# A change to a kernel

A Trainium2 kernel in Tile. Each change is traced through the code before it is run; then its result is given, and at the end why.

## The inputs

From the reference program:

~~~python
D_MODEL = 1024
BATCH = 1
SEQ = 512
DEPTH = 1
CHUNK = 64
HEAD_DIM = 64
N_HEADS_A = 8
N_HEADS_B = 8
WIDTH_A = N_HEADS_A * HEAD_DIM
WIDTH_B = N_HEADS_B * HEAD_DIM
LEFT_CHUNKS = 8
BAND = (LEFT_CHUNKS + 1) * CHUNK
MAX_REL = 128
N_REL = 2 * MAX_REL + 1
SB_BLOCK = 128
N_EXPERTS = 16
N_GROUPS = 4
EXPERTS_PER_GROUP = N_EXPERTS // N_GROUPS
TOP_K = 2
D_EXPERT = 512
ALPHA = (2 * DEPTH) ** 0.25
BETA_INIT = (8 * DEPTH) ** -0.25
LN_EPS = 1e-5
SPLIT_A = 3 * WIDTH_A
SPLIT_B = SPLIT_A + 3 * WIDTH_B
PROJ_COLS = SPLIT_B + 2 * D_MODEL
kernel_name = "hybrid_chunked_relpos_stickbreaking_grouped_moe_deepnorm"
_drawn_inputs = setup_inputs
def setup_inputs(seed: int = 0) -> dict:
    key = jax.random.key(seed)
    ks = jax.random.split(key, 16)
    f32 = jnp.float32
    col_scale = np.ones((PROJ_COLS,), np.float32)
    col_scale[2 * WIDTH_A:3 * WIDTH_A] = BETA_INIT
    col_scale[SPLIT_A + 2 * WIDTH_B:SPLIT_B] = BETA_INIT
    x = jax.random.normal(ks[0], (BATCH, SEQ, D_MODEL), f32)
    w_in = jax.random.normal(ks[1], (DEPTH, D_MODEL, PROJ_COLS), f32) * D_MODEL ** -0.5 * jnp.asarray(col_scale)
    rel_bias = jax.random.normal(ks[2], (DEPTH, N_HEADS_A, N_REL), f32) * 0.1
    w_up_a = jax.random.normal(ks[3], (DEPTH, WIDTH_A, D_MODEL), f32) * WIDTH_A ** -0.5 * BETA_INIT
    w_up_b = jax.random.normal(ks[4], (DEPTH, WIDTH_B, D_MODEL), f32) * WIDTH_B ** -0.5 * BETA_INIT
    w_out = jax.random.normal(ks[5], (DEPTH, D_MODEL, D_MODEL), f32) * D_MODEL ** -0.5 * BETA_INIT
    ln1_g = 1.0 + 0.02 * jax.random.normal(ks[6], (DEPTH, D_MODEL), f32)
    ln1_b = 0.02 * jax.random.normal(ks[7], (DEPTH, D_MODEL), f32)
    w_router = jax.random.normal(ks[8], (D_MODEL, N_EXPERTS), f32) * D_MODEL ** -0.5
    b_router = 0.01 * jax.random.normal(ks[9], (N_EXPERTS,), f32)
    w_gate = jax.random.normal(ks[10], (DEPTH, N_EXPERTS, D_MODEL, D_EXPERT), f32) * D_MODEL ** -0.5 * BETA_INIT
    w_up = jax.random.normal(ks[11], (DEPTH, N_EXPERTS, D_MODEL, D_EXPERT), f32) * D_MODEL ** -0.5 * BETA_INIT
    w_down = jax.random.normal(ks[12], (DEPTH, N_EXPERTS, D_EXPERT, D_MODEL), f32) * D_EXPERT ** -0.5 * BETA_INIT
    ln2_g = 1.0 + 0.02 * jax.random.normal(ks[13], (DEPTH, D_MODEL), f32)
    ln2_b = 0.02 * jax.random.normal(ks[14], (DEPTH, D_MODEL), f32)
    return {"x": x, "w_in": w_in, "rel_bias": rel_bias, "w_up_a": w_up_a, "w_up_b": w_up_b,
            "w_out": w_out, "ln1_g": ln1_g, "ln1_b": ln1_b, "w_router": w_router,
            "b_router": b_router, "w_gate": w_gate, "w_up": w_up, "w_down": w_down,
            "ln2_g": ln2_g, "ln2_b": ln2_b}
def setup_inputs(seed=0):
    import zlib
    import numpy as np
    out = dict(_drawn_inputs(seed))
    spreads = {}
    factors = {'rel_bias': 8.0, 'w_up_a': 4.006, 'b_router': 16.346, 'ln2_g': 7.529, 'ln2_b': 7.885}
    for name, (base, spread) in spreads.items():
        noise = np.random.default_rng([zlib.crc32(name.encode()), seed]).standard_normal(out[name].shape)
        drawn = base * np.exp(spread * noise) if base else spread * noise
        out[name] = __import__('jax').numpy.asarray(drawn.astype(out[name].dtype))
    for name, factor in factors.items():
        out[name] = (out[name] * factor).astype(out[name].dtype)
    return out
~~~

## The kernel

This version passes the check below. Parts that the changes do not touch are left out, as marked.

~~~python
from contextlib import ExitStack
import concourse.bass as bass
import concourse.tile as tile
from concourse import mybir
from concourse._compat import with_exitstack
F32 = mybir.dt.float32
F32R = mybir.dt.float32r
BF = mybir.dt.bfloat16
I32 = mybir.dt.int32
AF = mybir.ActivationFunctionType
OP = mybir.AluOpType
AX = mybir.AxisListType
P = 128
S = 512
D = 1024
KT = D // P
NT = S // P
HD = 64
NE = 16
DE = 512
CAP = 128
ALPHA = 2.0 ** 0.25
EPS = 1e-5
SCALE = HD ** -0.5
NEG = -1.0e30
BIG = 16384
TINY = 2.0 ** -126
NG = 8
NRAW = 22
NRAW3 = 11
AHEAD = 4
RAW1 = 2
EARLY = 2
RING = 4
NXG = 2
LASTP = 180
WARM = 8
WARM2 = 18
NWO1 = 2
@with_exitstack
def kernel_body(ctx: ExitStack, tc: tile.TileContext, xT, x, wq, wv, relr, wupa, wupb, wout,
                      ln1g, ln1b, wrt, brt, gbc, wg, wu, wd, ln2g, ln2b, out):
    nc = tc.nc
    PSUM = bass.MemoryType.PSUM
    def sb(name, bufs=1, side="left"):
        return tc.tile_pool(name=name, bufs=bufs, side=side, reuse_waits="tile")
    def ps(name):
        return tc.tile_pool(name=name, bufs=1, space=PSUM, reuse_waits="tile")
    const = ctx.enter_context(sb("const"))
    ring = ctx.enter_context(sb("ring"))
    dram = ctx.enter_context(tc.tile_pool(name="dram", bufs=1, space=bass.MemoryType.DRAM))
    ctx.enter_context(nc.allow_non_contiguous_dma(reason="row layouts"))
    x1d = dram.tile([S, D], F32, name="x1d")
    accd = dram.tile([S, D], F32, name="accd")
    jp = const.tile([P, P], I32, name="jp")
    nc.gpsimd.iota(jp, pattern=[[1, P]], base=0, channel_multiplier=-1)
    ident = const.tile([P, P], F32, name="ident")
    nc.vector.tensor_scalar(ident, jp, 0.0, None, op0=OP.is_equal)
    identb = const.tile([P, P], BF, name="identb")
    nc.vector.tensor_scalar(identb, jp, 0.0, None, op0=OP.is_equal)
    sbmask = const.tile([P, P], BF, name="sbmask")
    nc.vector.tensor_scalar(sbmask, jp, 0.0, NEG, op0=OP.is_ge, op1=OP.mult)
    tri = const.tile([P, P], BF, name="tri")
    nc.vector.tensor_scalar(tri, jp, 0.0, None, op0=OP.is_gt)
    mhalf = const.tile([P, 1], F32, name="mhalf")
    nc.gpsimd.memset(mhalf, -0.5)
    ones = const.tile([P, P], BF, name="ones")
    nc.gpsimd.memset(ones, 1.0)
    onesf = const.tile([P, P], F32, name="onesf")
    nc.gpsimd.memset(onesf, 1.0)
    slots = const.tile([P, P], F32, name="slots")
    nc.gpsimd.iota(slots, pattern=[[1, P]], base=1, channel_multiplier=0,
                   allow_small_or_imprecise_dtypes=True)
    off4 = const.tile([P, NT], F32, name="off4")
    nc.gpsimd.iota(off4, pattern=[[-P, NT]], base=1, channel_multiplier=0,
                   allow_small_or_imprecise_dtypes=True)
    c4 = const.tile([P, 4], F32, name="c4")
    nc.gpsimd.iota(c4, pattern=[[-1, 4]], base=4, channel_multiplier=0, allow_small_or_imprecise_dtypes=True)
    tie = const.tile([P, 4, 4], F32, name="tie")
    nc.gpsimd.iota(tie, pattern=[[-1, 4], [1, 4]], base=0, channel_multiplier=0, allow_small_or_imprecise_dtypes=True)
    nc.vector.tensor_scalar(tie, tie, 0.0, -TINY, op0=OP.is_lt, op1=OP.mult)
    tokf = const.tile([P, NT, NE], F32, name="tokf")
    nc.gpsimd.iota(tokf, pattern=[[P, NT], [0, NE]], base=BIG, channel_multiplier=1,
                   allow_small_or_imprecise_dtypes=True)
    part = const.tile([P, 1], BF, name="part")
    nc.gpsimd.iota(part, pattern=[[0, 1]], base=0, channel_multiplier=1, allow_small_or_imprecise_dtypes=True)
    aux = const.tile([P, NT], BF, name="aux")
    nc.gpsimd.iota(aux, pattern=[[P, NT]], base=-BIG, channel_multiplier=0,
                   allow_small_or_imprecise_dtypes=True)
    wide = const.tile([P, 512], BF, name="wide")
    nc.vector.memset(wide, 1.0)
    ordered, pe_order = [False], [False]
    def ko(ins):
        pe = pe_order[0] and ins.ins.engine == mybir.EngineType.PE
        return tc.keep_in_program_order(ins) if ordered[0] or pe else ins
    def split_hi(raw, eng="a"):
        hi = ring.tile([P, 1024], F32R, name="whi", bufs=RING)
        lo = ring.tile([P, 1024], F32R, name="wlo", bufs=RING)
        if eng == "a":
            ko(nc.scalar.activation(hi, raw, AF.Copy))
        else:
            ko(nc.vector.tensor_copy(hi, raw))
        return raw, hi, lo
    def split_lo(raw, hi, lo, eng="v"):
        e = nc.vector if eng == "v" else nc.gpsimd
        ko(e.tensor_tensor(lo, raw, hi.bitcast(F32), op=OP.subtract))
        return hi, lo
    def split(raw, eng="a", leng="v"):
        return split_lo(*split_hi(raw, eng), leng)
    def split_w(src):
        raw = raw1.tile([P, 1024], F32, name="raw", bufs=RAW1)
        nc.sync.dma_start(raw, src)
        return split(raw)
    def busy(o, n):
        for _ in range(n):
            ko(nc.tensor.matmul(o, wide[:, :P], wide, start=True, stop=True))
    def mm3(o, ahi, alo, bhi, blo, start, stop):
        ko(nc.tensor.matmul(o, ahi, bhi, start=start, stop=False))
        ko(nc.tensor.matmul(o, ahi, blo, start=False, stop=False))
        ko(nc.tensor.matmul(o, alo, bhi, start=False, stop=stop))
    e_r1 = ExitStack()
    raw1 = e_r1.enter_context(sb("raw1", side="right"))
    e_o = ExitStack()
    opool = e_o.enter_context(sb("o", side="right"))
    e_x = ExitStack()
    xpool = e_x.enter_context(sb("xt", side="right"))
    e_g = ExitStack()
    gpool = e_g.enter_context(sb("gates", side="right"))
    e_at = ExitStack()
    at = e_at.enter_context(sb("at", side="right"))
    aps = e_at.enter_context(ps("aps"))
    xhi = xpool.tile([P, KT, S], F32R, name="xhi")
    xlo = xpool.tile([P, KT, S], F32R, name="xlo")
    VT = []
    OH = [opool.tile([P, 4, S], F32R, name=f"ohi{b}") for b in range(2)]
    OL = [opool.tile([P, 4, S], F32R, name=f"olo{b}") for b in range(2)]
    def load_x(c, first):
        raw = at.tile([P, 1024], F32, name="xr", bufs=2)
        if c == 0:
            w = raw1.tile([P, 1024], F32, name="raw", bufs=RAW1)
            hi = ring.tile([P, 1024], F32R, name="whi", bufs=RING)
            lo = ring.tile([P, 1024], F32R, name="wlo", bufs=RING)
# ... lines 143 to 159 left out
    def values(b):
        VT.append(at.tile([P, NT, 512], F32, name=f"v{b}"))
        acc = [aps.tile([P, 512], F32, name="s" if i < 2 else "tp", bufs=2) for i in range(NT)]
# ... lines 163 to 173 left out
    def project(col, done, psum=None):
        st = {}
        def step(kt):
            if kt == 0:
                st["w"] = split_w(wq[col])
                st["o"] = psum() if psum else aps.tile([P, S], F32, name="pj", bufs=3)
            hi, lo = st["w"]
            cs = slice(kt * P, (kt + 1) * P)
            mm3(st["o"], hi[:, cs], lo[:, cs], xhi[:, kt], xlo[:, kt], kt == 0, kt == KT - 1)
            if kt == KT - 1:
                done(st["o"])
        return [lambda kt=kt: step(kt) for kt in range(KT)]
    def qk_proj(b, pr):
        heads = [[], []]
        sgn = -SCALE if b == 0 else SCALE
        def q_done(pq):
            for h in range(2):
                hs = slice(h * HD, (h + 1) * HD)
                q = at.tile([P, S], F32R, name="q", bufs=4)
                nc.scalar.activation(q[0:HD], pq[hs], AF.Copy, scale=sgn)
                nc.vector.scalar_tensor_tensor(q[HD:P], pq[hs], sgn, q[0:HD].bitcast(F32),
                                               op0=OP.mult, op1=OP.subtract)
                heads[h].append(q)
        def k_done(pk):
            for h in range(2):
                hs = slice(h * HD, (h + 1) * HD)
                k1 = at.tile([P, S], F32R, name="k1", bufs=4)
                k2 = at.tile([P, S], F32R, name="k2", bufs=4)
                for z in range(2):
                    nc.scalar.activation(k1[z * HD:(z + 1) * HD], pk[hs], AF.Copy)
                for z in range(2):
                    nc.vector.tensor_tensor(k2[z * HD:(z + 1) * HD], pk[hs], k1[0:HD].bitcast(F32),
                                            op=OP.subtract)
                heads[h] += [k1, k2]
        return project(12 * b + pr, q_done), project(12 * b + 4 + pr, k_done), heads
    def scores(hd, i, mask):
        q, k1, k2 = hd
        n = (i + 1) * P
        nn = max(n, 256)
        s = aps.tile([P, S], F32, name="s", bufs=2)
        qs = q[:, i * P:(i + 1) * P]
        ko(nc.tensor.matmul(s[:, :nn], qs, k1[:, :nn], start=True, stop=False))
        ko(nc.tensor.matmul(s[:, :nn], qs, k2[:, :nn], start=False, stop=not mask))
        if mask:
            ko(nc.tensor.matmul(s[:, n - P:n], identb, sbmask, start=False, stop=True))
        return s
    class Head:
        def __init__(self, b, pr, h, hd):
            self.b, self.h, self.head, self.hd = b, h, 2 * pr + h, hd
            self.p, self.off = [], 0
        def S(self, i):
            (self.softmax if self.b == 0 else self.sticks)(i)
        def softmax(self, i):
            if i == 0:
                self.tb = at.tile([P, S], F32, name="bt", bufs=2)
# ... lines 229 to 231 left out
                self.st = at.tile([P, 3, NT], F32, name="st", bufs=2)
# ... lines 233 to 235 left out
            l = at.tile([P, S], F32, name="l", bufs=2)
            nc.vector.tensor_tensor_reduce(l[:, :n], s[:, :n], self.tb[:, S - n:], scale=1.0, scalar=-NEG,
                                           op0=OP.add, op1=OP.min, accum_out=st[:, 0, i:i + 1])
            p = at.tile([P, S], F32, name="p", bufs=6)
# ... lines 240 to 244 left out
        def sticks(self, i):
            n = (i + 1) * P
            s = scores(self.hd, i, True)
            kp = at.tile([P, S], F32, name="l", bufs=2)
            nc.scalar.activation(kp[:, :n], s[:, :n], AF.Sigmoid, scale=-1.0)
            bt = at.tile([P, S], F32, name="bt", bufs=2)
            nc.scalar.activation(bt[:, :n], s[:, :n], AF.Sigmoid)
            g = at.tile([P, S], F32, name="g", bufs=2)
            nc.vector.tensor_tensor_scan(g[:, :n][:, ::-1], kp[:, :n][:, ::-1], kp[:, :n][:, ::-1],
                                         1.0, op0=OP.mult, op1=OP.bypass)
            p = at.tile([P, S], F32, name="p", bufs=6)
# ... lines 256 to 258 left out
        def T(self, u):
            if u == 0:
                self.pT = at.tile([P, 1280], F32, name="pT", bufs=2)
            tp = aps.tile([P, S], F32, name="tp", bufs=2)
# ... lines 263 to 272 left out
        def V(self, pv):
            hs = slice(self.h * HD, (self.h + 1) * HD)
            cs = slice(self.head * HD, (self.head + 1) * HD)
            off = 0
            for j in range(NT):
                n = S - j * P
                ko(nc.tensor.matmul(pv[hs, j * P:], VT[self.b][:, j, cs], self.pT[:, off:off + n],
                                    start=j == 0, stop=j == NT - 1))
                off += n
    logits = []
    def gate(c, b, g, psum=None):
        def done(pg):
            if phase[0]:
                nc.scalar.activation(g, pg, AF.Sigmoid)
            else:
                nc.scalar.activation(g, pg, AF.Copy)
                logits.append(g)
        return project(24 + 8 * b + c, done, psum)
    early, queue, phase = {}, [], [0]
    for n in range(NG):
        c, b = divmod(n, 2)
        early[c, b] = gpool.tile([P, S], F32, name=f"ge{n}")
        queue += gate(c, b, early[c, b])
    def run(steps, n=KT):
        for f in steps[:n]:
            f()
        del steps[:n]
    pe_order[0] = True
    pairs = [(b, pr) for b in range(2) for pr in range(4)]
    busy(aps.tile([P, S], F32, name="pv", bufs=1), WARM)
# ... lines 303 to 308 left out
    def products(k):
        b, pr = pairs[k // 2]
        if k % 2 == 0:
            pvs.append(aps.tile([P, S], F32, name="pv", bufs=1))
        heads_[k].V(pvs[-1])
        if k % 2:
            nc.scalar.activation(OH[b][:, pr], pvs[-1], AF.Copy)
            nc.vector.tensor_tensor(OL[b][:, pr], pvs[-1], OH[b][:, pr].bitcast(F32), op=OP.subtract)
    pvs = []
    for k in range(2 * len(pairs)):
# ... lines 319 to 323 left out
        H = Head(b, pr, k % 2, heads[k % 2])
        if k % 2 == 0:
            nxt = None
            if k // 2 + 1 < len(pairs):
                Q, K, nxt = qk_proj(*pairs[k // 2 + 1])
                F = [Q, K]
            else:
                F = [queue, queue]
# ... lines 332 to 367 left out
    e_m = ExitStack()
    keep = ctx.enter_context(sb("keep"))
    raw3 = ctx.enter_context(sb("raw3"))
    x1p = e_m.enter_context(sb("x1"))
    mp = e_m.enter_context(sb("m"))
    mps = e_m.enter_context(ps("mps"))
    xn = [x1p.tile([P, D], F32, name=f"xn{i}") for i in range(NT)]
    lnw = x1p.tile([P, 2, D], F32, name="lnw")
    nc.scalar.dma_start(lnw[:, 0], ln1g.to_broadcast([P, D]))
    nc.scalar.dma_start(lnw[:, 1], ln1b.to_broadcast([P, D]))
    wr = mp.tile([P, KT, NE], F32, name="wr")
    nc.scalar.dma_start(wr, wrt.rearrange("(k p) e -> p k e", p=P))
    gb = mp.tile([P, 2, KT], F32, name="gb")
    nc.scalar.dma_start(gb, gbc)
    br = mp.tile([1, NE], F32, name="br")
    nc.scalar.dma_start(br, brt)
    wrb = mp.tile([P, KT, NE], F32, name="wrb")
# ... lines 385 to 388 left out
    MH, ML = ([raw3.tile([P, KT, P], F32R, name=f"raw{NRAW + 2 * i + n}") for i in range(NT)] for n in range(2))
    rsum = mp.tile([P, 2, NE], F32, name="rsum")
# ... lines 391 to 393 left out
    pgb = mps.tile([P, 2, NE], F32, name="tx")
    nc.tensor.matmul(pgb, onesf, rsum, start=True, stop=True)
    gbw = mp.tile([P, 2, NE], F32, name="gbw")
    nc.vector.tensor_copy(gbw, pgb)
    wo = []
    for c2 in range(KT // 2):
        gates = {}
        for c in (2 * c2, 2 * c2 + 1):
            for b in range(2):
                if (c, b) in early:
                    g = early[c, b]
                else:
                    g = mp.tile([P, S], F32, name=f"g{b}", bufs=2)
                    run(gate(c, b, g, lambda: mps.tile([P, S], F32, name="a", bufs=3)))
                gates[c, b] = g
        for b, wup in enumerate((wupa, wupb)):
            hi, lo = split_w(wup[c2])
            for c in (2 * c2, 2 * c2 + 1):
                g = gates[c, b]
                pu = mps.tile([P, S], F32, name="a", bufs=3)
                for kt in range(4):
                    cs = slice(kt * 256 + (c % 2) * P, kt * 256 + (c % 2) * P + P)
                    mm3(pu, hi[:, cs], lo[:, cs], OH[b][:, kt], OL[b][:, kt], kt == 0, kt == 3)
                nc.vector.tensor_tensor(g, g, pu, op=OP.mult)
        if c2 == 3:
            wo = [split_w(wout[0, c]) for c in range(NWO1)]
        for c in (2 * c2, 2 * c2 + 1):
            m = gates[c, 0]
            nc.vector.tensor_tensor(m, m, gates[c, 1], op=OP.add)
            for i in range(NT):
                ts = slice(i * P, (i + 1) * P)
                nc.scalar.activation(MH[i][:, c], m[:, ts], AF.Copy)
                nc.vector.tensor_tensor(ML[i][:, c], m[:, ts], MH[i][:, c].bitcast(F32), op=OP.subtract)
    e_g.close()
    e_x.close()
    e_o.close()
    e_r1.close()
    rawp = ctx.enter_context(sb("raw2", side="right"))
    mp2 = e_m.enter_context(sb("m2"))
    loaded, nbig = [], [0]
    nwo = 8 - NWO1
    rota = [*range(nwo, NRAW), *range(nwo), *range(NRAW, NRAW + NRAW3)]
    def slot(n):
        return n if n < nwo else rota[(n - nwo) % len(rota)]
    def place(n, dt=F32):
        return (rawp if n < NRAW else raw3 if n < NRAW + 8 else raw4).tile([P, 1024], dt, name=f"raw{n}")
    def big(dt=F32):
        n = slot(nbig[0])
        nbig[0] += 1
        return place(n, dt)
    def load2(src):
        raw = big()
        nc.sync.dma_start(raw, src)
        return raw
# ... lines 448 to 450 left out
    for e in range(NE + 1):
# ... lines 452 to 456 left out
        stream += gu[AHEAD:]
    def prefetch(hold=False):
        n = len(loaded)
        if n < len(stream):
            raw = big()
            if hold:
                ko(nc.gpsimd.memset(raw[0:1, 0:1], 0.0))
            o = raw if len(stream[n].shape) == 2 else raw.rearrange("p (k f) -> p k f", k=2)
            ko(nc.sync.dma_start(o, stream[n]))
            loaded.append(raw)
    used = []
    def next_w(hi=False):
        n = len(used)
        k = n % 12
        if hi:
            used.append(n)
            return split_hi(loaded[n])
        pool = n < LASTP and k in (1, 4, 7, 10)
        r = split(loaded[n], "v" if k == 7 and n > 8 else "a", "g" if pool else "v")
        used.append(n)
        if n >= 4:
            prefetch()
        return r
    po = [mps.tile([P, 512], F32, name="o", bufs=4) for _ in range(NT)]
    for c in range(4):
        hi, lo = wo[c]
# ... lines 483 to 488 left out
    stt = [mp.tile([P, 4 if i == NT - 1 else 2, 6], F32, name=f"lnst{i}") for i in range(NT)]
    def residual(i, hs, po):
        ko(nc.vector.scalar_tensor_tensor(xn[i][:, hs], xn[i][:, hs], ALPHA, po, op0=OP.mult, op1=OP.add))
        w = 256 if i == NT - 1 else 512
        for k in range(hs.start // w, hs.stop // w):
            ko(nc.vector.bn_stats(stt[i][:, k], xn[i][:, k * w:(k + 1) * w]))
    h0, h1 = slice(0, 512), slice(512, D)
    q2, q3 = slice(512, 768), slice(768, D)
# ... lines 497 to 499 left out
    for _ in range(NRAW):
        prefetch()
    def small(name, dt=F32):
        return mp.tile([P, NT, NE], dt, name=name)
    lofs = small("lofs")
    lg = keep.tile([P, NT, NE], F32, name="lg")
    mb = keep.tile([P, NT, NE], BF, name="mb")
    pos = keep.tile([P, NT, NE], F32, name="pos")
    vmax = keep.tile([P, NT], F32, name="vmax")
    rs = keep.tile([P, NT], F32, name="rs")
    idx = keep.tile([P, NE], I32, name="idx")
    lp = mps.tile([P, 2, NT, NE], F32, name="tx")
    mvs = []
    def bc(t, n):
        return t[:, :, None].to_broadcast([P, NT, n])
    xts = {}
    def router_t(i, hf, a=0, b=4):
        tp = mps.tile([P, 512], F32, name="a", bufs=3)
        for k in range(a, b):
            kt = 4 * hf + k
            ko(nc.tensor.transpose(tp[:, k * P:(k + 1) * P], xn[i][:, kt * P:(kt + 1) * P], ident))
        if a == 0:
            xts[i, hf] = mp.tile([P, 512], F32, name=f"g{hf}", bufs=2)
        cs = slice(a * P, b * P)
        ko(nc.scalar.activation(xts[i, hf][:, cs], tp[:, cs], AF.Copy))
    def router_m(i, hf, a=0, b=4):
        for k in range(a, b):
            ko(nc.tensor.matmul(lp[:, hf, i], xts[i, hf][:, k * P:(k + 1) * P], wr[:, 4 * hf + k],
                                start=k == 0, stop=k == 3))
    def norm_stats(i):
        mv = mp.tile([P, 4], F32, name="lnmv", bufs=4)
        mvs.append(mv)
        ko(nc.vector.bn_aggr(mv[:, 0:2], stt[i].rearrange("p a b -> p (a b)")))
        ko(nc.vector.tensor_scalar(mv[:, 1:2], mv[:, 1:2], EPS, None, op0=OP.add))
        ko(nc.gpsimd.tensor_tensor(rs[:, i:i + 1], mv[:, 1:2], mhalf, op=OP.pow))
    def offset_mean(i):
        ko(nc.vector.scalar_tensor_tensor(lofs[:, i], gbw[:, 0], mvs[i][:, 0:1], lp[:, 0, i],
                                          op0=OP.mult, op1=OP.subtract))
    def offsets(i):
        mv = mvs[i]
        ko(nc.vector.tensor_tensor(mv[:, 2:3], mv[:, 1:2], rs[:, i:i + 1], op=OP.mult))
        ko(nc.vector.scalar_tensor_tensor(lofs[:, i], gbw[:, 1], mv[:, 2:3], lofs[:, i],
                                          op0=OP.mult, op1=OP.subtract))
    x1s = []
    def norm(i):
        mv = mvs[i]
        ko(nc.vector.scalar_tensor_tensor(mv[:, 3:4], mv[:, 0:1], -1.0, rs[:, i:i + 1], op0=OP.mult, op1=OP.mult))
        ko(nc.scalar.activation(xn[i], xn[i], AF.Identity, bias=mv[:, 3:4], scale=rs[:, i:i + 1]))
        for k, op in enumerate((OP.mult, OP.add)):
            for hs in (h0, h1):
                ko(nc.gpsimd.tensor_tensor(xn[i][:, hs], xn[i][:, hs], lnw[:, k, hs], op=op))
    def store(d, i, hs=slice(0, D)):
        ko(nc.sync.dma_start(d[i * P:(i + 1) * P, hs], x1s[i][:, hs]))
    pp = mps.tile([P, NT, NE], F32, name="o", bufs=4)
    def route(i):
        v = lg[:, i].rearrange("p (g e) -> p g e", g=4)
        ko(nc.vector.tensor_tensor_reduce(lg[:, i], lp[:, 1, i], lofs[:, i], scale=1.0, scalar=NEG,
                                          op0=OP.add, op1=OP.max, accum_out=vmax[:, i:i + 1]))
        gm, en, og, d, c, rk = (mp.tile([P] + sh, F32, name=n, bufs=2) for n, sh in (
            ("gm", [4]), ("en", [4]), ("og", [4]), ("d", [4, 4, 4]), ("c", [4, 4, 4]), ("rk", [4, 4])))
        kk = mp.tile([P, 1], F32, name="kk", bufs=2)
        ko(nc.vector.tensor_reduce(gm, v, axis=AX.X, op=OP.max))
        ko(nc.vector.tensor_tensor(d, v[:, :, None, :].to_broadcast([P, 4, 4, 4]),
                                   v[:, :, :, None].to_broadcast([P, 4, 4, 4]), op=OP.subtract))
        ko(nc.vector.scalar_tensor_tensor(en, gm, vmax[:, i:i + 1], c4, op0=OP.is_equal, op1=OP.mult))
        ko(nc.vector.tensor_tensor(c, d, tie[:, None].to_broadcast([P, 4, 4, 4]), op=OP.is_gt))
        ko(nc.vector.tensor_reduce(kk, en, axis=AX.X, op=OP.max))
        ko(nc.vector.tensor_reduce(rk, c, axis=AX.X, op=OP.add))
        ko(nc.vector.tensor_scalar(og, en, kk, None, op0=OP.is_equal))
        ko(nc.vector.scalar_tensor_tensor(mb[:, i].rearrange("p (g e) -> p g e", g=4), rk, 2.0,
                                          og[:, :, None].to_broadcast([P, 4, 4]), op0=OP.is_lt, op1=OP.mult))
    def positions(i):
        ko(nc.tensor.matmul(pp[:, i], tri, mb[:, i], start=True, stop=i == 0))
        for j in range(i):
            ko(nc.tensor.matmul(pp[:, i], ones, mb[:, j], start=False, stop=j == i - 1))
        ko(nc.vector.scalar_tensor_tensor(pos[:, i], pp[:, i], 1.0, mb[:, i], op0=OP.add, op1=OP.mult))
    def slot_onehot(e, oh=None, a=0, b=NT):
        if oh is None:
            oh = keep.tile([P, NT, P], BF, name="oh", bufs=2)
        ko(nc.vector.tensor_tensor(oh[:, a:b], slots[:, None, :].to_broadcast([P, b - a, P]),
                                   pos[:, a:b, e:e + 1].to_broadcast([P, b - a, P]), op=OP.is_equal))
        return oh
    def slot_rows(e, oh, pi):
        for i in range(NT):
            ko(nc.tensor.matmul(pi, oh[:, i], part, start=i == 0, stop=False))
            ko(nc.tensor.matmul(pi, oh[:, i], aux[:, i:i + 1], start=False, stop=i == NT - 1))
    def slot_weights(e, oh, pw):
        for i in range(NT):
            ko(nc.tensor.matmul(pw, oh[:, i], wp[:, i, e], start=i == 0, stop=i == NT - 1))
    def slot_tables(a, b, ohs, psum, tag):
        pi = psum.tile([P, b - a, 4], F32, **tag)
        for e in range(a, b):
            oh = ohs[e] if ohs else lateoh
            if not ohs:
                slot_rows(e, oh, pi[:, e - a, 0:1])
            slot_weights(e, oh, pi[:, e - a, 1:4])
        if not ohs:
            ko(nc.vector.tensor_scalar(idx[:, a:b], pi[:, :, 0], float(BIG), None, op0=OP.add))
        ko(nc.vector.tensor_reduce(wsl[:, a:b], pi[:, :, 1:4], axis=AX.X, op=OP.add))
    lateoh = None
    p2 = {}
    def out_proj(i, a, b, cols=slice(0, 512)):
        if a == 0 and cols.start == 0:
            p2[i] = mps.tile([P, 512], F32, name="o", bufs=4)
        for kt in range(a, b):
            hi, lo = wo[kt // 2]
            ws = slice((kt % 2) * 512 + cols.start, (kt % 2) * 512 + cols.stop)
            mm3(p2[i][:, cols], MH[i][:, kt], ML[i][:, kt], hi[:, ws], lo[:, ws], kt == 0, kt == KT - 1)
        if b == KT:
            residual(i, slice(512 + cols.start, 512 + cols.stop), p2[i][:, cols])
    ordered[0] = True
    for i in range(NT - 1):
# ... lines 612 to 624 left out
        else:
            router_m(i - 1, 1)
            offset_mean(i - 1)
            offsets(i - 1)
            route(i - 1)
        out_proj(i, 3, 5)
        if i == 0:
            router_m(1, 0)
            router_t(2, 0)
        elif i == 1:
            router_t(3, 0)
        out_proj(i, 5, 7)
        if i < 2:
            router_m(2 + i, 0)
        out_proj(i, 7, KT)
        norm_stats(i)
        if i:
            positions(i - 1)
        for n in range(EARLY):
            prefetch()
    ohs = [slot_onehot(e, None, 0, 2) for e in range(2)]
    x1s.append(mp2.tile([P, D], F32, name="x1o"))
    ca, cb = slice(0, 256), slice(256, 512)
    out_proj(3, 0, 4, ca)
    router_t(2, 1)
    norm(2)
    store(x1d, 2)
    store(accd, 2)
    out_proj(3, 4, 6, ca)
    router_m(2, 1)
    offset_mean(2)
    offsets(2)
    route(2)
    out_proj(3, 6, KT, ca)
    out_proj(3, 0, 4, cb)
    router_t(3, 1, 0, 2)
    out_proj(3, 4, 6, cb)
    positions(2)
    for e in range(2):
        slot_onehot(e, ohs[e], 2, 3)
    out_proj(3, 6, KT, cb)
    router_m(3, 1, 0, 2)
    norm_stats(3)
    router_t(3, 1, 2, 4)
    offset_mean(3)
    x3 = x1s[3]
    for hs in (h0, h1):
        ko(nc.vector.scalar_tensor_tensor(x3[:, hs], xn[3][:, hs], mvs[3][:, 0:1], lnw[:, 0, hs],
                                          op0=OP.subtract, op1=OP.mult))
    router_m(3, 1, 2, 4)
    ko(nc.vector.scalar_tensor_tensor(x3[:, q3], x3[:, q3], rs[:, 3:4], lnw[:, 1, q3], op0=OP.mult, op1=OP.add))
    for hs in (h0, q2):
        ko(nc.scalar.activation(x3[:, hs], x3[:, hs], AF.Copy, scale=rs[:, 3:4]))
        ko(nc.gpsimd.tensor_tensor(x3[:, hs], x3[:, hs], lnw[:, 1, hs], op=OP.add))
    for hs in (h0, h1):
        store(x1d, 3, hs)
    offsets(3)
    route(3)
    positions(3)
    xgb = [keep.tile([P, D], F32, name=f"xg{j}") for j in range(NXG)]
    for t in xgb:
        nc.gpsimd.memset(t, 0.0)
    def gather(e):
        ko(nc.gpsimd.indirect_dma_start(
            out=xgb[e % NXG], out_offset=None, in_=x1d,
            in_offset=bass.IndirectOffsetOnAxis(ap=idx[:, e:e + 1], axis=0),
            bounds_check=S - 1, oob_is_err=False))
    pis = []
    for e in range(2):
        slot_onehot(e, ohs[e], 3, 4)
        pis.append(mps.tile([P, 1], F32, name="o", bufs=4))
        slot_rows(e, ohs[e], pis[e])
    for e in range(2):
        ko(nc.vector.tensor_scalar(idx[:, e:e + 1], pis[e], float(BIG), None, op0=OP.add))
        gather(e)
    pre = [next_w(hi=True) for _ in range(4)]
    for n in range(EARLY):
        prefetch(n == 0)
        if n == 0:
            store(accd, 3)
    pr = keep.tile([P, NT, NE], F32, name="pr")
    ko(nc.vector.tensor_tensor(pr, lg, bc(vmax, NE), op=OP.subtract))
    ko(nc.vector.tensor_tensor(pr, pr, bc(rs, NE), op=OP.mult))
    ko(nc.scalar.activation(pr, pr, AF.Exp))
    pc = mps.tile([P, NE], F32, name="o", bufs=4)
    for i in range(NT):
        ko(nc.tensor.matmul(pc, ones, mb[:, i], start=i == 0, stop=i == NT - 1))
    busy(mps.tile([P, 512], F32, name="a", bufs=3), WARM2)
    ci = keep.tile([P, 1], I32, name="ci")
    cm = mp.tile([P, 1], F32, name="cm")
    for n in range(2):
        split_lo(*pre[n], "v")
    ko(nc.vector.tensor_reduce(cm, pc, axis=AX.X, op=OP.max))
    ko(nc.vector.tensor_copy(ci, cm))
    e_m.close()
    raw4 = ctx.enter_context(sb("raw4"))
    ep = ctx.enter_context(sb("ep"))
    eps_ = ctx.enter_context(ps("eps"))
    for n in range(NRAW3 + 4 - NT * EARLY):
        prefetch()
    for n in range(2, 4):
        split_lo(*pre[n], "g")
    cnt = nc.values_load(ci[0:1, 0:1], min_val=0, max_val=S)
    wet = keep.tile([P, NE, NT], F32, name="wet")
    wp = keep.tile([P, NT, NE, 3], BF, name="wp")
    wsl = keep.tile([P, NE], F32, name="wsl")
    def token_weights():
        sm = ep.tile([P, NT, 1], F32, name="sm")
        rest = wet.rearrange("p e t -> p t e")
        for k, out in enumerate((pr, rest)):
            ko(nc.vector.tensor_reduce(sm, pr, axis=AX.X, op=OP.add))
            ko(nc.vector.reciprocal(sm, sm))
            ko(nc.vector.scalar_tensor_tensor(out, pr, (1.0, 1.0 / ALPHA)[k], sm.to_broadcast([P, NT, NE]),
                                              op0=OP.mult, op1=OP.mult))
            if k == 0:
                ko(nc.vector.tensor_tensor(pr, pr, mb, op=OP.mult))
        for k in range(3):
            ko(nc.vector.tensor_copy(wp[:, :, :, k], rest))
            if k < 2:
                new = ep.tile([P, NT, NE], F32, name=f"rest{k}")
                ko(nc.vector.tensor_tensor(new, rest, wp[:, :, :, k], op=OP.subtract))
                rest = new
    xgt = {}
    def transpose_x(e, hf):
        gh, gl = xgt[e, hf] = [ep.tile([P, 4, P], F32R, name=n, bufs=3) for n in ("gh", "gl")]
        xg = xgb[e % NXG]
        tp = eps_.tile([P, 512], F32, name="tx")
        for k in range(4):
            kt = 4 * hf + k
            ko(nc.tensor.transpose(tp[:, k * P:(k + 1) * P], xg[:, kt * P:(kt + 1) * P], ident))
        t3_ = tp.rearrange("p (k t) -> p k t", k=4)
        ko(nc.scalar.activation(gh, t3_, AF.Copy))
        ko(nc.vector.tensor_tensor(gl, t3_, gh.bitcast(F32), op=OP.subtract))
    def weights():
        return pre.pop(0)[-2:]
    def ahead():
        if len(used) < len(stream) and len(pre) < RING - 1:
            pre.append(next_w())
    def down(e, hh, hl):
        py = [eps_.tile([P, 512], F32, name=f"py{j}") for j in range(2)]
        def mm(c, hf, hi, lo):
            ws = slice(hf * 512, (hf + 1) * 512)
            mm3(py[hf], hh[:, c], hl[:, c], hi[:, ws], lo[:, ws], c == 0, c == 3)
        if e == NE - 1:
            yh, yl = big(F32R), big(F32R)
            w4 = []
            for hf in range(2):
                for c in range(4):
                    if hf == 0:
                        w4.append(weights())
                    mm(c, hf, *w4[c])
                    if hf == 0:
# ... lines 777 to 788 left out
        y = ep.tile([P, D], F32, name="y")
        for hf in range(2):
# ... lines 791 to 794 left out
    def general():
        names = [slot(nbig[0] + n) for n in range(6)]
        nbig[0] += 6
        def at_(n, shape=None):
            t = place(names[n])
            return t if shape is None else t[:, :shape[0] * shape[1]].rearrange("p (k t) -> p k t", k=shape[0])
        with tc.If(cnt > CAP):
            ov = ep.tile([P, NT, NE], F32, name="ov")
            nc.vector.tensor_scalar(ov, pos, float(CAP), -float(BIG), op0=OP.is_gt, op1=OP.mult)
            nc.vector.tensor_tensor(ov, ov, tokf, op=OP.add)
            oi = ep.tile([P, NE, NT], I32, name="oi")
            nc.vector.tensor_copy(oi.rearrange("p e t -> p t e"), ov)
            oid = dram.tile([P, NE, NT], I32, name="oid")
            nc.gpsimd.dma_start(oid, oi)
            wed = dram.tile([P, NE, NT], F32, name="wed")
            nc.gpsimd.dma_start(wed, wet)
            with tc.For_i(0, NE, 1) as ei:
                oe = ep.tile([P, 1, NT], I32, name="oe")
                nc.gpsimd.dma_start(oe, oid[:, bass.ds(ei, 1)])
                we = ep.tile([P, 1, NT], F32, name="we")
                nc.gpsimd.dma_start(we, wed[:, bass.ds(ei, 1)])
                for i in range(NT):
# ... lines 817 to 819 left out
                    for hf in range(2):
                        tp = eps_.tile([P, 512], F32, name="tx")
# ... lines 822 to 825 left out
                    gu = [eps_.tile([P, DE], F32, name=f"py{j}") for j in range(2)]
# ... lines 827 to 837 left out
                    tp = eps_.tile([P, 512], F32, name="tx")
# ... lines 839 to 843 left out
                    for hf in range(2):
                        yp = eps_.tile([P, 512], F32, name="th")
                        for c in range(2):
# ... lines 847 to 850 left out
                            for k in range(2):
                                nc.tensor.matmul(yp, ht[:, 2 * c + k], wt[:, k],
                                                 start=c + k == 0, stop=c + k == 2)
                        nc.scalar.activation(y[:, hf * 512:(hf + 1) * 512], yp, AF.Copy,
                                             scale=we[:, 0, i:i + 1])
                    nc.gpsimd.indirect_dma_start(
                        out=accd, out_offset=bass.IndirectOffsetOnAxis(ap=oe[:, 0, i:i + 1], axis=0),
                        in_=y, in_offset=None, bounds_check=S - 1, oob_is_err=False,
                        compute_op=OP.add)
    def hidden_t(h):
        tp = eps_.tile([P, 512], F32, name="th")
        for k in range(4):
            ko(nc.tensor.transpose(tp[:, k * P:(k + 1) * P], h[:, k * P:(k + 1) * P], ident))
        hh = ep.tile([P, 4, P], F32R, name="hh")
        hl = ep.tile([P, 4, P], F32R, name="hl")
        t3_ = tp.rearrange("p (k t) -> p k t", k=4)
        ko(nc.scalar.activation(hh, t3_, AF.Copy))
        ko(nc.vector.tensor_tensor(hl, t3_, hh.bitcast(F32), op=OP.subtract))
        return hh, hl
    lnw2, base = [], []
    def final_loads():
        for src in (ln2g, ln2b):
            lnw2.append(big())
            nc.sync.dma_start(lnw2[-1], src.to_broadcast([P, D]))
        gid = ep.tile([P, NT + 1], F32, name="gid")
        ko(nc.vector.tensor_copy(gid[:, NT:], idx[:, NE - 1:]))
        ko(nc.vector.tensor_scalar(gid[:, :NT], off4, gid[:, NT:], None, op0=OP.add))
        for i in range(NT):
            ko(nc.vector.tensor_scalar(sel[:, i * P:(i + 1) * P], slots, gid[:, i:i + 1], None, op0=OP.is_equal))
    def final_base():
        for i in range(NT):
            base.append(big())
            nc.sync.dma_start(base[i], accd[i * P:(i + 1) * P])
    sel = ep.tile([P, S], F32R, name="sel")
    transpose_x(0, 0)
    for e in range(NE):
        pgu = [eps_.tile([P, DE], F32, name=n, bufs=2) for n in ("pg", "pu")]
        for c in range(8):
# ... lines 889 to 897 left out
            if e == 0 and c == 3:
                slot_tables(0, 2, ohs, eps_, dict(name="th"))
                lateoh = slot_onehot(2)
            if e == 0 and c == 5:
                slot_tables(2, 3, {}, eps_, dict(name="th"))
            if c == 6 and late:
                slot_tables(e + 3, e + 4, {}, eps_, dict(name="th"))
# ... lines 905 to 910 left out
            if c == 7:
                h = ep.tile([P, DE], F32, name="h")
# ... lines 913 to 917 left out
            if c == (3 if e else 5) and late:
                lateoh = slot_onehot(e + 3)
            if c == (3 if e else 5) and e + 2 < NE:
                gather(e + 2)
            if e == NE - 1 and c == 5:
                ordered[0] = False
                general()
                ordered[0] = True
                final_base()
    hid = hidden_t(h)
    yhl = down(NE - 1, *hid)
    pf, mvs, xos = {}, [], []
    def combine(i, hf):
        ws = slice(hf * 512, (hf + 1) * 512)
        pf[i, hf] = eps_.tile([P, 512], F32, name=("pg", "pu")[hf], bufs=2)
        for n in range(2):
            ko(nc.tensor.matmul(pf[i, hf], sel[:, i * P:(i + 1) * P], yhl[n][:, ws], start=n == 0, stop=n == 1))
    def norm_add(i, hf):
        ws = slice(hf * 512, (hf + 1) * 512)
        if hf == 0:
            mvs.append(ep.tile([P, 8], F32, name="mv", bufs=4))
        mv = mvs[i]
        ko(nc.vector.tensor_tensor_reduce(base[i][:, ws], pf[i, hf], base[i][:, ws], scale=1.0, scalar=0.0,
                                          op0=OP.add, op1=OP.add, accum_out=mv[:, hf:hf + 1]))
    def norm_square(i):
        mv = mvs[i]
        ko(nc.vector.tensor_scalar(mv[:, 2:3], mv[:, 0:1], mv[:, 1:2], -1.0 / D, op0=OP.add, op1=OP.mult))
        sq = big()
        for hf in range(2):
            ws = slice(hf * 512, (hf + 1) * 512)
            ko(nc.scalar.activation(sq[:, ws], base[i][:, ws], AF.Square, bias=mv[:, 2:3],
                                    accum_out=mv[:, 3 + hf:4 + hf]))
    def norm_gain(i):
        xos.append(big())
        ko(nc.vector.scalar_tensor_tensor(xos[i], base[i], mvs[i][:, 2:3], lnw2[0], op0=OP.add, op1=OP.mult))
    def norm_dev(i):
        mv = mvs[i]
        ko(nc.vector.tensor_tensor(mv[:, 5:6], mv[:, 3:4], mv[:, 4:5], op=OP.add))
        ko(nc.vector.tensor_scalar(mv[:, 5:6], mv[:, 5:6], 1.0 / D, EPS / ALPHA ** 2, op0=OP.mult, op1=OP.add))
        ko(nc.gpsimd.tensor_tensor(mv[:, 6:7], mv[:, 5:6], mhalf, op=OP.pow))
        ko(nc.scalar.activation(xos[i], xos[i], AF.Copy, scale=mv[:, 6:7]))
    def norm_out(i):
        xo = xos[i]
        for hf in range(2):
            ws = slice(hf * 512, (hf + 1) * 512)
            ko((nc.gpsimd if i < 2 else nc.vector).tensor_tensor(xo[:, ws], xo[:, ws], lnw2[1][:, ws], op=OP.add))
        nc.sync.dma_start(out[i * P:(i + 1) * P], xo)
# ... lines 965 to 996 left out
def kernel(x, w_in, rel_bias, w_up_a, w_up_b, w_out, ln1_g, ln1_b, w_router, b_router,
# ... lines 998 to 1009 left out
    def up(a):
        return c(a[0].reshape(4, P, 4, 256).transpose(2, 1, 0, 3)).reshape(4, P, 1024)
# ... lines 1012 to 1021 left out
    for name, a in host.items():
        arrays[f"in_{name}_dram"] = a
        args.append(nc.dram_tensor(f"in_{name}_dram", a.shape, mybir.dt.from_np(a.dtype),
                                   kind="ExternalInput").ap())
    args.append(nc.dram_tensor("out_0_dram", (S, D), F32, kind="ExternalOutput").ap())
# ... lines 1027 to 1031 left out
~~~

## The check

Each version is built for the chip and then run in the instruction-level simulator with its race detector on. The run must end, and the outputs must be finite and agree with the reference within bounds. A version can fail by a data race, a semaphore race, a deadlock, NaN or inf, wrong values, a read of memory that it has not written, or a refusal by the build. The simulator fills memory that was never written with NaN and refuses most reads of bytes that still belong to an earlier tile. Tile gives a tile its slot at its first write; tiles of one tag take their slots in the order in which the code first writes them, while other ready work may be reordered; a deadlock over slots is found when the kernel is built. The race detector takes semaphore waits and drains, with what follows from them, as order. Queue order serves between TensorE's matmuls and transposes, except in the row-tile case below; on another engine it does not order a compute instruction's write after an earlier compute instruction's read, whatever the distance. It also counts as data races, when nothing orders them, two engines on one PSUM bank and 32-partition quadrant, reads included; two matmuls from different row tiles of one tiling mode into one bank and quadrant; and two Pool instructions in which different Q7 cores both read or both write the same 16 partitions, the cores being counted from each operand's start partition. A wait on an engine's compute instruction covers its earlier compute instructions. Most reads of SBUF or PSUM bytes last written under another tensor's name are refused, padding included.

## Change 1, to the kernel above

~~~diff
--- before.py
+++ after.py
@@ -26,7 +26,7 @@
 BIG = 16384
 TINY = 2.0 ** -126
 NG = 8
-NRAW = 22
+NRAW = 23
 NRAW3 = 11
 AHEAD = 4
 RAW1 = 2
@@ -429,7 +429,6 @@
     e_o.close()
     e_r1.close()
     rawp = ctx.enter_context(sb("raw2", side="right"))
-    mp2 = e_m.enter_context(sb("m2"))
     loaded, nbig = [], [0]
     nwo = 8 - NWO1
     rota = [*range(nwo, NRAW), *range(nwo), *range(NRAW, NRAW + NRAW3)]
@@ -545,9 +544,11 @@
         mv = mvs[i]
         ko(nc.vector.scalar_tensor_tensor(mv[:, 3:4], mv[:, 0:1], -1.0, rs[:, i:i + 1], op0=OP.mult, op1=OP.mult))
         ko(nc.scalar.activation(xn[i], xn[i], AF.Identity, bias=mv[:, 3:4], scale=rs[:, i:i + 1]))
+        for hs in (h0, h1):
+            norm_affine(i, hs, nc.gpsimd if i < 2 or hs == h0 else nc.vector)
+    def norm_affine(i, hs, eng):
         for k, op in enumerate((OP.mult, OP.add)):
-            for hs in (h0, h1):
-                ko(nc.gpsimd.tensor_tensor(xn[i][:, hs], xn[i][:, hs], lnw[:, k, hs], op=op))
+            ko(eng.tensor_tensor(xn[i][:, hs], xn[i][:, hs], lnw[:, k, hs], op=op))
     def store(d, i, hs=slice(0, D)):
         ko(nc.sync.dma_start(d[i * P:(i + 1) * P, hs], x1s[i][:, hs]))
     pp = mps.tile([P, NT, NE], F32, name="o", bufs=4)
@@ -579,10 +580,10 @@
         ko(nc.vector.tensor_tensor(oh[:, a:b], slots[:, None, :].to_broadcast([P, b - a, P]),
                                    pos[:, a:b, e:e + 1].to_broadcast([P, b - a, P]), op=OP.is_equal))
         return oh
-    def slot_rows(e, oh, pi):
-        for i in range(NT):
+    def slot_rows(e, oh, pi, nt=NT):
+        for i in range(nt):
             ko(nc.tensor.matmul(pi, oh[:, i], part, start=i == 0, stop=False))
-            ko(nc.tensor.matmul(pi, oh[:, i], aux[:, i:i + 1], start=False, stop=i == NT - 1))
+            ko(nc.tensor.matmul(pi, oh[:, i], aux[:, i:i + 1], start=False, stop=i == nt - 1))
     def slot_weights(e, oh, pw):
         for i in range(NT):
             ko(nc.tensor.matmul(pw, oh[:, i], wp[:, i, e], start=i == 0, stop=i == NT - 1))
@@ -640,90 +641,120 @@
         norm_stats(i)
         if i:
             positions(i - 1)
-        for n in range(EARLY):
-            prefetch()
+        if i < 2:
+            for n in range(EARLY):
+                prefetch()
     ohs = [slot_onehot(e, None, 0, 2) for e in range(2)]
-    x1s.append(mp2.tile([P, D], F32, name="x1o"))
+    xgb = [keep.tile([P, D], F32, name=f"xg{j}") for j in range(NXG)]
+    for t in xgb:
+        ko(nc.gpsimd.memset(t, 0.0))
+    def gather(e, rows=None):
+        ko(nc.gpsimd.indirect_dma_start(
+            out=xgb[e % NXG], out_offset=None, in_=x1d,
+            in_offset=bass.IndirectOffsetOnAxis(ap=idx[:, e:e + 1] if rows is None else rows, axis=0),
+            bounds_check=S - 1, oob_is_err=False))
+    x3 = big()
+    x1s.append(x3)
     ca, cb = slice(0, 256), slice(256, 512)
     out_proj(3, 0, 4, ca)
     router_t(2, 1)
-    norm(2)
-    store(x1d, 2)
-    store(accd, 2)
     out_proj(3, 4, 6, ca)
     router_m(2, 1)
     offset_mean(2)
     offsets(2)
     route(2)
+    norm(2)
+    store(x1d, 2)
     out_proj(3, 6, KT, ca)
+    p2[3] = mps.tile([P, 512], F32, name="o", bufs=4)
     out_proj(3, 0, 4, cb)
+    positions(2)
+    slot_onehot(0, ohs[0], 2, 3)
     router_t(3, 1, 0, 2)
     out_proj(3, 4, 6, cb)
-    positions(2)
-    for e in range(2):
-        slot_onehot(e, ohs[e], 2, 3)
+    pia = mps.tile([P, 1], F32, name="o", bufs=4)
+    slot_rows(0, ohs[0], pia, NT - 1)
+    idxa = keep.tile([P, 1], I32, name="idxa")
+    ko(nc.vector.tensor_scalar(idxa, pia, float(BIG), None, op0=OP.add))
+    gather(0, idxa)
+    prefetch(True)
+    for n in range(EARLY - 1):
+        prefetch()
     out_proj(3, 6, KT, cb)
     router_m(3, 1, 0, 2)
     norm_stats(3)
     router_t(3, 1, 2, 4)
+    pre = [next_w(hi=True)]
     offset_mean(3)
-    x3 = x1s[3]
-    for hs in (h0, h1):
+    def norm_mean(hs):
         ko(nc.vector.scalar_tensor_tensor(x3[:, hs], xn[3][:, hs], mvs[3][:, 0:1], lnw[:, 0, hs],
                                           op0=OP.subtract, op1=OP.mult))
-    router_m(3, 1, 2, 4)
-    ko(nc.vector.scalar_tensor_tensor(x3[:, q3], x3[:, q3], rs[:, 3:4], lnw[:, 1, q3], op0=OP.mult, op1=OP.add))
-    for hs in (h0, q2):
+    def norm_rest(hs):
         ko(nc.scalar.activation(x3[:, hs], x3[:, hs], AF.Copy, scale=rs[:, 3:4]))
         ko(nc.gpsimd.tensor_tensor(x3[:, hs], x3[:, hs], lnw[:, 1, hs], op=OP.add))
-    for hs in (h0, h1):
         store(x1d, 3, hs)
+    norm_mean(h0)
+    router_m(3, 1, 2, 4)
+    norm_rest(h0)
     offsets(3)
     route(3)
+    pre.append(next_w(hi=True))
+    norm_mean(h1)
+    norm_rest(h1)
     positions(3)
-    xgb = [keep.tile([P, D], F32, name=f"xg{j}") for j in range(NXG)]
-    for t in xgb:
-        nc.gpsimd.memset(t, 0.0)
-    def gather(e):
-        ko(nc.gpsimd.indirect_dma_start(
-            out=xgb[e % NXG], out_offset=None, in_=x1d,
-            in_offset=bass.IndirectOffsetOnAxis(ap=idx[:, e:e + 1], axis=0),
-            bounds_check=S - 1, oob_is_err=False))
-    pis = []
+    oh3 = keep.tile([P, P], F32, name="oh3")
+    ko(nc.vector.tensor_scalar(oh3, slots, pos[:, 3, 0:1], None, op0=OP.is_equal))
+    for n in range(2):
+        split_lo(*pre[n], "v")
+    def first_x(hf, tp):
+        for k in range(4):
+            fs = slice((4 * hf + k) * P, (4 * hf + k + 1) * P)
+            ko(nc.tensor.matmul(tp[:, k * P:(k + 1) * P], xgb[0][:, fs], ident, start=True, stop=False))
+            ko(nc.tensor.matmul(tp[:, k * P:(k + 1) * P], x3[:, fs], oh3, start=False, stop=True))
+    e_m.close()
+    raw4 = ctx.enter_context(sb("raw4"))
+    ep = ctx.enter_context(sb("ep"))
+    eps_ = ctx.enter_context(ps("eps"))
+    xgt = {}
+    def transpose_x(e, hf):
+        gh, gl = xgt[e, hf] = [ep.tile([P, 4, P], F32R, name=n, bufs=3) for n in ("gh", "gl")]
+        xg = xgb[e % NXG]
+        tp = eps_.tile([P, 512], F32, name="tx")
+        if e == 0:
+            first_x(hf, tp)
+        for k in range(4 if e else 0):
+            kt = 4 * hf + k
+            ko(nc.tensor.transpose(tp[:, k * P:(k + 1) * P], xg[:, kt * P:(kt + 1) * P], ident))
+        t3_ = tp.rearrange("p (k t) -> p k t", k=4)
+        ko(nc.scalar.activation(gh, t3_, AF.Copy))
+        ko(nc.vector.tensor_tensor(gl, t3_, gh.bitcast(F32), op=OP.subtract))
+    transpose_x(0, 0)
+    pre += [next_w(hi=True) for _ in range(2)]
+    store(accd, 2)
+    store(accd, 3)
+    for n in range(NRAW3 + 3 - (NT - 1) * EARLY):
+        prefetch()
+    slot_onehot(1, ohs[1], 2, 3)
     for e in range(2):
         slot_onehot(e, ohs[e], 3, 4)
-        pis.append(mps.tile([P, 1], F32, name="o", bufs=4))
-        slot_rows(e, ohs[e], pis[e])
+    pi2 = eps_.tile([P, 2], F32, name="th")
     for e in range(2):
-        ko(nc.vector.tensor_scalar(idx[:, e:e + 1], pis[e], float(BIG), None, op0=OP.add))
-        gather(e)
-    pre = [next_w(hi=True) for _ in range(4)]
-    for n in range(EARLY):
-        prefetch(n == 0)
-        if n == 0:
-            store(accd, 3)
+        slot_rows(e, ohs[e], pi2[:, e:e + 1])
+    ko(nc.vector.tensor_scalar(idx[:, 0:2], pi2, float(BIG), None, op0=OP.add))
+    gather(1)
+    for n in range(2, 4):
+        split_lo(*pre[n], "g")
     pr = keep.tile([P, NT, NE], F32, name="pr")
     ko(nc.vector.tensor_tensor(pr, lg, bc(vmax, NE), op=OP.subtract))
     ko(nc.vector.tensor_tensor(pr, pr, bc(rs, NE), op=OP.mult))
     ko(nc.scalar.activation(pr, pr, AF.Exp))
-    pc = mps.tile([P, NE], F32, name="o", bufs=4)
+    pc = eps_.tile([P, NE], F32, name="th")
     for i in range(NT):
         ko(nc.tensor.matmul(pc, ones, mb[:, i], start=i == 0, stop=i == NT - 1))
-    busy(mps.tile([P, 512], F32, name="a", bufs=3), WARM2)
     ci = keep.tile([P, 1], I32, name="ci")
-    cm = mp.tile([P, 1], F32, name="cm")
-    for n in range(2):
-        split_lo(*pre[n], "v")
+    cm = keep.tile([P, 1], F32, name="cm")
     ko(nc.vector.tensor_reduce(cm, pc, axis=AX.X, op=OP.max))
     ko(nc.vector.tensor_copy(ci, cm))
-    e_m.close()
-    raw4 = ctx.enter_context(sb("raw4"))
-    ep = ctx.enter_context(sb("ep"))
-    eps_ = ctx.enter_context(ps("eps"))
-    for n in range(NRAW3 + 4 - NT * EARLY):
-        prefetch()
-    for n in range(2, 4):
-        split_lo(*pre[n], "g")
     cnt = nc.values_load(ci[0:1, 0:1], min_val=0, max_val=S)
     wet = keep.tile([P, NE, NT], F32, name="wet")
     wp = keep.tile([P, NT, NE, 3], BF, name="wp")
@@ -744,17 +775,6 @@
                 new = ep.tile([P, NT, NE], F32, name=f"rest{k}")
                 ko(nc.vector.tensor_tensor(new, rest, wp[:, :, :, k], op=OP.subtract))
                 rest = new
-    xgt = {}
-    def transpose_x(e, hf):
-        gh, gl = xgt[e, hf] = [ep.tile([P, 4, P], F32R, name=n, bufs=3) for n in ("gh", "gl")]
-        xg = xgb[e % NXG]
-        tp = eps_.tile([P, 512], F32, name="tx")
-        for k in range(4):
-            kt = 4 * hf + k
-            ko(nc.tensor.transpose(tp[:, k * P:(k + 1) * P], xg[:, kt * P:(kt + 1) * P], ident))
-        t3_ = tp.rearrange("p (k t) -> p k t", k=4)
-        ko(nc.scalar.activation(gh, t3_, AF.Copy))
-        ko(nc.vector.tensor_tensor(gl, t3_, gh.bitcast(F32), op=OP.subtract))
     def weights():
         return pre.pop(0)[-2:]
     def ahead():
@@ -882,7 +902,6 @@
             base.append(big())
             nc.sync.dma_start(base[i], accd[i * P:(i + 1) * P])
     sel = ep.tile([P, S], F32R, name="sel")
-    transpose_x(0, 0)
     for e in range(NE):
         pgu = [eps_.tile([P, DE], F32, name=n, bufs=2) for n in ("pg", "pu")]
         for c in range(8):
~~~

### Trace

1. Hunks in order.
 - `NRAW` goes from 22 to 23: right-side pool `raw2` gains one 4096 B slot, and the names `raw22` and up shift.
 - Pool `m2` goes.
 - `norm` is split through `norm_affine`, with h1 of i=2 on Vector.
 - `slot_rows` takes `nt`.
 - `prefetch` leaves trip i=2.
 - `xgb` and `gather` move up; `x3 = big()` replaces `x1o`.
 - `p2[3]` is taken twice; `pia` (tag "o"), `idxa`, an early `gather(0, idxa)` and two prefetches are added.
 - The `x3` chain is reordered; `oh3` and `first_x` are new.
 - `e_m.close()` moves up, before `transpose_x(0, 0)`, both `accd` stores, `pi2`, `pc` and `cm`; `busy(..., WARM2)` goes.

2. Raw slots. `nwo = 6`; `rota` = 6..22, 0..5, 23..33, so 34 long. The six wout loads take 0..5. The 23 prefetches take positions 0..22, ending on slots 0..5. Trips i=0 and 1 take raw23..26, which are MH0, ML0, MH1, ML1, each already read by `out_proj(i, 7, KT)`. `x3` takes position 27, raw27 = MH[2], whose last reader is in trip 2. `prefetch(True)` takes raw28 = ML[2].

3. The next prefetch takes raw29 = MH[3], and `out_proj(3, 6, KT, cb)` still reads MH[3] later in the code. Is that a cycle? The DMA on SP waits for PE matmuls. Those need `slot_rows(0)` ahead of them on PE, hence `positions(2)`, Vector work and PSUM, but nothing behind that DMA on SP. `store(x1d, 2)`, which the gather needs, is in front of it. The old code had the same shape: its last seven prefetches reached slots 8 and 9 while `split_lo(*pre[n], "g")` was still to read them. Cross-engine lateness is therefore accepted, and there is no cycle.

4. Later prefetches: `11 + 3 - 6 = 8`, positions 30..37: raw30 (ML3, finished), raw31..33 in `raw4`, then 6..9, the slots of `loaded[0..3]`. This closes as in step 3.

5. Values. `idxa` covers tiles 0..2. An empty slot gives 0 + 16384, out of bounds, and leaves the zeros of `memset`. Tile 3 arrives through `x3[:,fs]` against `oh3`, built from `pos[:, 3, 0:1]`. Both matmuls give [feature, slot], and each slot has one source. aux values such as -16256 are exact in bf16. The gather names all of `x1d` before rows 384..511 are written, but its in-bounds indices stay below 384. The arithmetic holds.

6. PSUM tag "o", 4 buffers: `pp`, first `p2[3]`, second `p2[3]`, `pia`. The first `p2[3]` is finished with by `residual` on columns 0:256. With cb, `cols.start` is 256, so no third tile appears, and kt==0 starts the group. The slots suffice.

7. Ring: `pre[0]` takes the `whi` slot of `wo[0]`, last read at kt=1 of cb, earlier on PE. No trouble there.

8. Pool closing. `e_m` holds `x1`, `m` and `mps`. After the moved `e_m.close()`, which reads still touch its tiles? `cm` was moved to `keep`, `pc` to `eps_`, `pi2` to `eps_`; `lg`, `vmax`, `rs`, `mb` and `pos` are in `keep`; `x3` is in `raw3`. That leaves `store(accd, 2)`, which reads `x1s[2]`.

9. What is `x1s[2]`? The append is in omitted lines, but `norm(2)` writes the normalised row only into `xn[2]`, and `store(x1d, 2)` right after it reads `x1s[2]` as the normalised row. No printed line copies it, so it is `xn[2]`, from `x1p`, a pool of `e_m`. The old code issued both stores of tile 2 before the close; now the second comes after `raw4` and `ep` are opened over that space. `raw4` begins where `x1` began, so raw31..33 lie on xn0..xn2, and `ep` tiles follow on. `transpose_x(0, 0)` already writes `ep` tiles before this store. A tile is read after its pool has been given back. `store(accd, 3)` reads raw27 and is safe.

10. How that might show, if it is a fault: the builder may refuse use of a tile from a closed pool, or the read may meet reassigned bytes. If releases follow every accessor, later ones included, the raw33 DMA would wait for the store and the result would be right. The Trainium skill does not say, so this fault is likely but not certain.

11. Space after the close, in bytes per partition with tiles padded to 32: const 4576; ring 2·4·4096 = 32768; keep 12000 before, now plus `oh3` 512, `idxa` 32, `cm` 32 = 12576; raw3 32768; raw2 23·4096 = 94208; raw4 12288. Sum 189184.

12. `ep`, printed tiles: gh and gl 12288, y 4096, hh and hl 4096, h 2048, sel 2048 = 24576; rest0/1 512; ov and oi 512; sm, oe, we, gid 128; mv 128. Sum 25856. Total 215040. The Trainium skill's SBUF page gives about 208 KiB usable, 224 less the 16 KiB descriptor scratch: 212992. That is 2048 over, before any omitted tile. The old total was 210368, which fitted.

13. Space before the close: const 4576, ring 32768, keep 12576, raw3 32768, x1 24576, m about 11680, raw2 94208: 213152, about 160 over with padding. The old figure, with `m2`, was 212608, about 384 under. Removing `m2` paid for the extra raw slot only until `e_m` closes; afterwards the 4096 B is pure growth. The limit is approximate, so this is strong but not absolute.

14. Neighbours: Vector's h1 multiply and add in `norm_affine`, and the Pool work on h0, are ordered by Tile's dependencies; operands start at partition 0. `oh3` takes a float32 [P,1] scalar, which is legal.

15. Ranking: both main findings are met at build time. The space total passes the stated limit on every schedule, and `store(accd, 2)` uses a tile of a closed pool. Forecast: a refusal by the build. If both were tolerated, the stale read in step 9 would be the next risk, and the remaining arithmetic would pass.

Verdict before the run: the build refuses it (chance of passing: 30 in 100).

### Result

The version was refused by the build.

~~~text
ValueError: Not enough space for pool "raw2" with 92 kb per partition, max_allocated=0 in MemoryType.SB. There was 91.6875 kb per partition left
  Pool allocated at kernel.py:431
  line 1047, in kernel: kernel_body(tc, *args)
~~~

## Trying a fix

Step 13 found it: `NRAW = 23` makes `raw2` the message's 92 kb against 91.6875 left, 320 bytes short. Step 12's second excess needs the same 4096 bytes; `oh3` can reuse `jp`'s 512. Step 9's late `store(accd, 2)` moves before the close as a precaution.

~~~diff
--- before.py
+++ after.py
@@ -27,5 +27,5 @@
 TINY = 2.0 ** -126
 NG = 8
-NRAW = 23
+NRAW = 22
 NRAW3 = 11
 AHEAD = 4
@@ -703,5 +703,5 @@
     norm_rest(h1)
     positions(3)
-    oh3 = keep.tile([P, P], F32, name="oh3")
+    oh3 = const.tile([P, P], F32, name="jp")
     ko(nc.vector.tensor_scalar(oh3, slots, pos[:, 3, 0:1], None, op0=OP.is_equal))
     for n in range(2):
@@ -712,4 +712,5 @@
             ko(nc.tensor.matmul(tp[:, k * P:(k + 1) * P], xgb[0][:, fs], ident, start=True, stop=False))
             ko(nc.tensor.matmul(tp[:, k * P:(k + 1) * P], x3[:, fs], oh3, start=False, stop=True))
+    store(accd, 2)
     e_m.close()
     raw4 = ctx.enter_context(sb("raw4"))
@@ -731,5 +732,4 @@
     transpose_x(0, 0)
     pre += [next_w(hi=True) for _ in range(2)]
-    store(accd, 2)
     store(accd, 3)
     for n in range(NRAW3 + 3 - (NT - 1) * EARLY):
~~~

`raw2` now asks for 88 KiB of 91.6875. After the close, the permanent pools exceed the old passing kernel by only 64 bytes, for `idxa` and `cm`. With 33 rotating slots and `x3` taking one, each later load waits for the same load as before. SP keeps its order. Remaining risks are a late reader of `jp` in left-out lines, and the early gather from the partly written `x1d`, which the build error hid. Chance of passing: 68 in 100.

The patched version passed the check.

The run confirms that the patched version fits; it was not run on a chip. The patch cures the fault but gives up the 23rd slot. The `oh3` and store edits were not tested alone. "each later load waits for the same load as before" is false: `x3` takes position 26, so load 32 now waits for load 0, loads 33 to 57 wait one load later than before, load 58 waits for `x3`, and only from load 59 is it the same. "of 91.6875" is false too: moving `oh3` out of `keep` frees 512 B, so 92.1875 KiB are left for `raw2`.

## Why change 1 failed

An open pool must fit in the bytes that the other open pools leave; the rule comes from the message. Dropping `mp2` freed 4096 B for `x1o`, exactly what the added slot takes. Nothing paid for the growth of `keep`, open together with `x1` and `m`: 576 B, less the 32 B of `cm` that left `m`, is 544 B. Working back, the kernel before the change had 224 B spare, which had protected it.

On a chip. The build refuses this version, so no program exists and nothing reaches a chip.

The trace in hindsight. Step 13 decided it, but its printed sum misses 160 B that left-out lines or the builder's limit must supply: "about 160 over with padding" is 320 by the message, and "about 384 under" is 224. Step 12 counted the printed tiles correctly, but `ep` was never reached, so its overflow is not run; the patched version removes 4608 B from that sum.

Step 9 rested on left-out lines for `x1s[2]`. Step 15 counts `store(accd, 2)` among findings "met at build time": the build's message names only the space for `raw2`, not that store, and does not bear this out. The patched version moves the store ahead of the close. Its pass bears out steps 5 to 7 in the simulator only, and of steps 3 and 4 that no cycle arises, with their `raw29` to `raw33` one lower and slots 6 to 9 unchanged.

To carry over. When a change adds a tile or a slot, even in place of a pool of equal size, add up in bytes every pool open when the next one opens, including small new tiles in a long-lived pool, and repeat the sum after each close.
